# Reordering of the early modulation-weight loads on the sync queue and of the modulation matmuls among the filter spectra and first hyena channels on the tensor engine

A Trainium2 kernel in raw Bass, reviewed for correctness before it was run.

## The reference

~~~python
import math
import jax
import jax.numpy as jnp
from jax import lax
import numpy as np
D_MODEL = 2048
BATCH = 1
SEQ = 128
DEPTH = 1
DEC_BATCH = 1
DEC_SEQ = 256
PAST_LEN = 128
GRID_W = 64
N_HEADS = 16
N_KV_HEADS = 4
HEAD_DIM = D_MODEL // N_HEADS
Q_WIDTH = N_HEADS * HEAD_DIM
KV_WIDTH = N_KV_HEADS * HEAD_DIM
HY_WIDTH = D_MODEL // 2
HY_SHORT_K = 3
HY_EMB_DIM = 33
HY_FILTER_HIDDEN = 64
HY_FAST_DECAY = 0.3
HY_SLOW_DECAY = 1.5
HY_DECAY_TARGET = 1e-2
N_BRANCH = 2
IN_WIDTH = Q_WIDTH + 2 * KV_WIDTH + 3 * HY_WIDTH + N_BRANCH * D_MODEL
N_EXPERTS = 16
EXPERT_FF = D_MODEL // 2
CAPACITY_FACTOR = 2
Q_BLOCK = 128
ROPE_THETA = 10000.0
NORM_EPS = 1e-6
kernel_name = 'hybrid_diffusion_attn_hyena_ec_step'
def rms_norm(x, g):
    xf = x.astype(jnp.float32)
    y = xf * lax.rsqrt(jnp.mean(xf * xf, axis=-1, keepdims=True) + NORM_EPS)
    return (y * g.astype(jnp.float32)).astype(x.dtype)
def modulate(x, shift, scale):
    return x * (1.0 + scale) + shift
def ada_modulation(cond, w_ada, b_ada):
    mod = jax.nn.silu(cond) @ w_ada + b_ada
    return jnp.split(mod[:, None, :], 6, axis=-1)
def axial_rope(x):
    L = x.shape[1]
    n_rows = L // GRID_W
    rows = jnp.repeat(jnp.arange(n_rows, dtype=jnp.float32), GRID_W)
    cols = jnp.tile(jnp.arange(GRID_W, dtype=jnp.float32), n_rows)
    half = HEAD_DIM // 2
    inv_freq = ROPE_THETA ** (-jnp.arange(0, half, 2, dtype=jnp.float32) / half)
    xf = x.astype(jnp.float32)
    def rot(xa, pos):
        ang = pos[:, None] * inv_freq[None, :]
        cos = jnp.cos(ang)[None, :, None, :]
        sin = jnp.sin(ang)[None, :, None, :]
        x1, x2 = jnp.split(xa, 2, axis=-1)
        return jnp.concatenate([x1 * cos - x2 * sin, x2 * cos + x1 * sin], axis=-1)
    out = jnp.concatenate([rot(xf[..., :half], rows), rot(xf[..., half:], cols)], axis=-1)
    return out.astype(x.dtype)
def blocked_attention(q, k, v):
    B, L, H, d = q.shape
    kv = k.shape[2]
    g = H // kv
    nb = L // Q_BLOCK
    qb = q.reshape(B, nb, Q_BLOCK, kv, g, d).transpose(1, 0, 2, 3, 4, 5)
    scale = d ** -0.5
    def one_block(qblk):
        s = jnp.einsum('bqkgd,bskd->bkgqs', qblk, k, preferred_element_type=jnp.float32) * scale
        p = jax.nn.softmax(s, axis=-1).astype(v.dtype)
        return jnp.einsum('bkgqs,bskd->bqkgd', p, v)
    o = lax.map(one_block, qb)
    return o.transpose(1, 0, 2, 3, 4, 5).reshape(B, L, H * d)
def centred_short_conv(u, w, b):
    L = u.shape[1]
    pad = HY_SHORT_K // 2
    up = jnp.pad(u, ((0, 0), (pad, pad), (0, 0)))
    y = b
    for i in range(HY_SHORT_K):
        y = y + up[:, i:i + L] * w[i]
    return y
def hyena_filter(L, f1_w, f1_b, sin_freq, f2_w, f2_b, f3_w):
    f32 = jnp.float32
    t = jnp.linspace(0.0, 1.0, L, dtype=f32)
    bands = (HY_EMB_DIM - 1) // 2
    w = 2.0 * math.pi * jnp.arange(L, dtype=f32) / L
    f = jnp.linspace(1e-4, bands - 1, bands, dtype=f32)
    ang = w[:, None] * f[None, :]
    z = jnp.concatenate([t[:, None], jnp.cos(ang), -jnp.sin(ang)], axis=-1)
    freq = sin_freq.astype(f32)
    h = jnp.sin(freq * (z @ f1_w.astype(f32) + f1_b.astype(f32)))
    h = jnp.sin(freq * (h @ f2_w.astype(f32) + f2_b.astype(f32)))
    h = h @ f3_w.astype(f32)
    max_decay = math.log(HY_DECAY_TARGET) / HY_FAST_DECAY
    min_decay = math.log(HY_DECAY_TARGET) / HY_SLOW_DECAY
    deltas = jnp.abs(jnp.linspace(min_decay, max_decay, HY_WIDTH, dtype=f32))
    decay = jnp.exp(-t[:, None] * deltas[None, :])
    h_fwd = h[:, :HY_WIDTH] * decay
    h_bwd = h[:, HY_WIDTH:] * decay
    return jnp.concatenate([h_fwd, jnp.zeros((1, HY_WIDTH), f32), h_bwd[1:][::-1]], axis=0)
def long_conv(u, h2, skip):
    L = u.shape[1]
    uf = jnp.fft.rfft(u.astype(jnp.float32), n=2 * L, axis=1)
    hf = jnp.fft.rfft(h2, n=2 * L, axis=0)
    y = jnp.fft.irfft(uf * hf[None], n=2 * L, axis=1)[:, :L]
    return (y + u.astype(jnp.float32) * skip.astype(jnp.float32)).astype(u.dtype)
def parallel_mixer(h, p, ctx_k, ctx_v):
    B, L, _ = h.shape
    proj = h @ p['w_in']
    o1 = Q_WIDTH
    o2 = o1 + KV_WIDTH
    o3 = o2 + KV_WIDTH
    o4 = o3 + 3 * HY_WIDTH
    q = rms_norm(proj[..., :o1].reshape(B, L, N_HEADS, HEAD_DIM), p['q_norm_g'])
    k = rms_norm(proj[..., o1:o2].reshape(B, L, N_KV_HEADS, HEAD_DIM), p['k_norm_g'])
    v = proj[..., o2:o3].reshape(B, L, N_KV_HEADS, HEAD_DIM)
    hy = proj[..., o3:o4]
    gate_attn, gate_hy = jnp.split(proj[..., o4:], N_BRANCH, axis=-1)
    if ctx_k is None:
        k_all, v_all = k, v
    else:
        q = axial_rope(q)
        k_all = jnp.concatenate([axial_rope(k), ctx_k.astype(k.dtype)], axis=1)
        v_all = jnp.concatenate([v, ctx_v.astype(v.dtype)], axis=1)
    y_attn = blocked_attention(q, k_all, v_all) @ p['w_attn_o']
    hy = centred_short_conv(hy, p['hy_conv_w'], p['hy_conv_b'])
    x0, x1, vh = jnp.split(hy, 3, axis=-1)
    filt = hyena_filter(L, p['hy_f1_w'], p['hy_f1_b'], p['hy_sin_freq'],
                        p['hy_f2_w'], p['hy_f2_b'], p['hy_f3_w'])
    z = long_conv(vh * x1, filt, p['hy_skip'])
    y_hy = (x0 * z) @ p['w_hy_o']
    merged = jax.nn.sigmoid(gate_attn) * y_attn + jax.nn.sigmoid(gate_hy) * y_hy
    return merged @ p['w_out'], k, v
def expert_choice_ffn(h, p):
    B, L, D = h.shape
    n = B * L
    cap = CAPACITY_FACTOR * n // N_EXPERTS
    xs = h.reshape(n, D)
    aff = jax.nn.softmax((xs @ p['w_router']).astype(jnp.float32), axis=-1)
    g, idx = lax.top_k(aff.T, cap)
    xe = xs[idx]
    a = jnp.einsum('ecd,edf->ecf', xe, p['w_exp_gate'])
    u = jnp.einsum('ecd,edf->ecf', xe, p['w_exp_up'])
    ye = jnp.einsum('ecf,efd->ecd', jax.nn.silu(a) * u, p['w_exp_down']) * g[..., None].astype(h.dtype)
    out = jnp.zeros((n, D), h.dtype).at[idx.reshape(-1)].add(ye.reshape(-1, D))
    return out.reshape(B, L, D)
def trunk_layer(x, mods, p, ctx_k, ctx_v):
    shift1, scale1, gate1, shift2, scale2, gate2 = mods
    h = modulate(rms_norm(x, p['g_pre_mix']), shift1, scale1)
    m, k, v = parallel_mixer(h, p, ctx_k, ctx_v)
    x = x + gate1 * rms_norm(m, p['g_post_mix'])
    h = modulate(rms_norm(x, p['g_pre_ffn']), shift2, scale2)
    f = expert_choice_ffn(h, p)
    x = x + gate2 * rms_norm(f, p['g_post_ffn'])
    return x, k, v
def setup_inputs(seed: int = 0) -> dict:
    key = jax.random.key(seed)
    ks = jax.random.split(key, 32)
    f32 = jnp.float32
    def nrm(k, shape, scale):
        return jax.random.normal(k, shape, f32) * scale
    def gain(k, shape):
        return 1.0 + 0.05 * jax.random.normal(k, shape, f32)
    D = D_MODEL
    H = HY_FILTER_HIDDEN
    return {
        'x_prompt': nrm(ks[0], (BATCH, SEQ, D), 1.0),
        'x_sample': nrm(ks[1], (DEC_BATCH, DEC_SEQ, D), 1.0),
        'cache_k_ctx': nrm(ks[2], (DEC_BATCH, DEPTH, PAST_LEN, N_KV_HEADS, HEAD_DIM), 1.0),
        'cache_v_ctx': nrm(ks[3], (DEC_BATCH, DEPTH, PAST_LEN, N_KV_HEADS, HEAD_DIM), 1.0),
        'c': nrm(ks[4], (DEC_BATCH, D), 1.0),
        'c_ctx': nrm(ks[5], (D,), 1.0),
        'w_ada': nrm(ks[6], (DEPTH, D, 6 * D), 0.2 * D ** -0.5),
        'b_ada': nrm(ks[7], (DEPTH, 6 * D), 0.02),
        'g_pre_mix': gain(ks[8], (DEPTH, D)),
        'g_post_mix': gain(ks[9], (DEPTH, D)),
        'g_pre_ffn': gain(ks[10], (DEPTH, D)),
        'g_post_ffn': gain(ks[11], (DEPTH, D)),
        'w_in': nrm(ks[12], (DEPTH, D, IN_WIDTH), D ** -0.5),
        'q_norm_g': gain(ks[13], (DEPTH, HEAD_DIM)),
        'k_norm_g': gain(ks[14], (DEPTH, HEAD_DIM)),
        'w_attn_o': nrm(ks[15], (DEPTH, Q_WIDTH, D), Q_WIDTH ** -0.5),
        'hy_conv_w': nrm(ks[16], (DEPTH, HY_SHORT_K, 3 * HY_WIDTH), HY_SHORT_K ** -0.5),
        'hy_conv_b': nrm(ks[17], (DEPTH, 3 * HY_WIDTH), 0.02),
        'hy_f1_w': nrm(ks[18], (DEPTH, HY_EMB_DIM, H), HY_EMB_DIM ** -0.5),
        'hy_f1_b': nrm(ks[19], (DEPTH, H), 0.02),
        'hy_sin_freq': gain(ks[20], (DEPTH, H)),
        'hy_f2_w': nrm(ks[21], (DEPTH, H, H), H ** -0.5),
        'hy_f2_b': nrm(ks[22], (DEPTH, H), 0.02),
        'hy_f3_w': nrm(ks[23], (DEPTH, H, 2 * HY_WIDTH), 0.02 * H ** -0.5),
        'hy_skip': nrm(ks[24], (DEPTH, HY_WIDTH), 0.5),
        'w_hy_o': nrm(ks[25], (DEPTH, HY_WIDTH, D), HY_WIDTH ** -0.5),
        'w_out': nrm(ks[26], (DEPTH, D, D), D ** -0.5),
        'w_router': nrm(ks[27], (DEPTH, D, N_EXPERTS), D ** -0.5),
        'w_exp_gate': nrm(ks[28], (DEPTH, N_EXPERTS, D, EXPERT_FF), D ** -0.5),
        'w_exp_up': nrm(ks[29], (DEPTH, N_EXPERTS, D, EXPERT_FF), D ** -0.5),
        'w_exp_down': nrm(ks[30], (DEPTH, N_EXPERTS, EXPERT_FF, D), EXPERT_FF ** -0.5),
    }
def reference(x_prompt, x_sample, cache_k_ctx, cache_v_ctx, c, c_ctx, w_ada, b_ada,
              g_pre_mix, g_post_mix, g_pre_ffn, g_post_ffn, w_in, q_norm_g, k_norm_g,
              w_attn_o, hy_conv_w, hy_conv_b, hy_f1_w, hy_f1_b, hy_sin_freq, hy_f2_w,
              hy_f2_b, hy_f3_w, hy_skip, w_hy_o, w_out, w_router, w_exp_gate, w_exp_up,
              w_exp_down):
    x = x_prompt
    y = x_sample
    new_k = []
    new_v = []
    for l in range(DEPTH):
        p = {
            'g_pre_mix': g_pre_mix[l], 'g_post_mix': g_post_mix[l],
            'g_pre_ffn': g_pre_ffn[l], 'g_post_ffn': g_post_ffn[l],
            'w_in': w_in[l], 'q_norm_g': q_norm_g[l], 'k_norm_g': k_norm_g[l],
            'w_attn_o': w_attn_o[l], 'hy_conv_w': hy_conv_w[l], 'hy_conv_b': hy_conv_b[l],
            'hy_f1_w': hy_f1_w[l], 'hy_f1_b': hy_f1_b[l], 'hy_sin_freq': hy_sin_freq[l],
            'hy_f2_w': hy_f2_w[l], 'hy_f2_b': hy_f2_b[l], 'hy_f3_w': hy_f3_w[l],
            'hy_skip': hy_skip[l], 'w_hy_o': w_hy_o[l], 'w_out': w_out[l],
            'w_router': w_router[l], 'w_exp_gate': w_exp_gate[l],
            'w_exp_up': w_exp_up[l], 'w_exp_down': w_exp_down[l],
        }
        mods_ctx = ada_modulation(c_ctx[None, :], w_ada[l], b_ada[l])
        x, k_ctx, v_ctx = trunk_layer(x, mods_ctx, p, None, None)
        new_k.append(k_ctx)
        new_v.append(v_ctx)
        mods_lat = ada_modulation(c, w_ada[l], b_ada[l])
        y, _, _ = trunk_layer(y, mods_lat, p, cache_k_ctx[:, l], cache_v_ctx[:, l])
    state_k_ctx = jnp.stack(new_k, axis=1)
    state_v_ctx = jnp.stack(new_v, axis=1)
    return (x, y, state_k_ctx, state_v_ctx)
_drawn_inputs = setup_inputs
def setup_inputs(seed=0):
    import zlib
    import numpy as np
    out = dict(_drawn_inputs(seed))
    spreads = {}
    factors = {'cache_k_ctx': 4.871,
     'cache_v_ctx': 3.754,
     'g_post_mix': 6.65,
     'g_post_ffn': 8.0,
     'q_norm_g': 8.0,
     'hy_conv_b': 8.0,
     'hy_f1_w': 3.262,
     'hy_f1_b': 8.0,
     'hy_sin_freq': 8.0,
     'hy_f2_w': 2.798,
     'hy_f2_b': 8.0,
     'hy_f3_w': 3.013}
    for name, (base, spread) in spreads.items():
        noise = np.random.default_rng([zlib.crc32(name.encode()), seed]).standard_normal(out[name].shape)
        drawn = base * np.exp(spread * noise) if base else spread * noise
        out[name] = jnp.asarray(drawn.astype(out[name].dtype))
    for name, factor in factors.items():
        out[name] = (out[name] * factor).astype(out[name].dtype)
    return out
~~~

## The kernel before

This version passed the check below.

Parts that the change does not touch are left out, as marked.

~~~python
from contextlib import ExitStack
import math
import numpy as np
import concourse.bass as bass
from concourse import mybir
F32 = mybir.dt.float32
ALU = mybir.AluOpType
ACT = mybir.ActivationFunctionType
AX_X = mybir.AxisListType.X
ds = bass.ds
P = 128
D = 2048
KT = D // P
NC_ = 512
HK = 8
TC, TL = 128, 256
T = TC + TL
TH = T // 2
MT = T // P
SEG = ((0, TC), (TC, T))
NH, NKV, HD = 16, 4, 128
GRP = NH // NKV
KVW = NKV * HD
HYW = D // 2
HYT = HYW // P
HYH = HYT // 2
PAIRS = range(2, 12)
PAST = 128
NE = 16
FF = D // 2
CAPC, CAPL = 2 * TC // NE, 2 * TL // NE
SLOTS = CAPC + CAPL
EPS = 1e-6
SCALE = HD ** -0.5
HF = 64
HE = 33
MAGIC = 1.5 * 2.0 ** 23
TWO_PI = 2.0 * math.pi
PI_A = 6.28125
PI_B = float(np.float32(np.round((TWO_PI - PI_A) * 2 ** 20) / 2 ** 20))
PI_C = float(np.float32(TWO_PI - PI_A - PI_B))
PI_IN = 3.1415925
ADA_A = 8
PIECES, RELEASES = 24, 21
# ... lines 45 to 48 left out
N_COLS = 296
T_ID, T_SEL2, T_SEL16, T_SLOT = 0, 128, 130, 146
N_TABS = 178
def paired(k):
    return slice(2 * P * (k // 2) + k % 2, 2 * P * (k // 2 + 1), 2)
def build(nc, x_prompt, x_sample, cache_k, cache_v, cols, w_ada, w_in_first, w_in, qk_g, w_attn_o, f1_w, f_vec, f2_w,
# ... lines 55 to 57 left out
    with ctx:
        def sb(name, n):
            return ctx.enter_context(nc.sbuf_tensor(name, [P, n], F32))
        def sem(name):
            return ctx.enter_context(nc.semaphore(name))
# ... lines 63 to 71 left out
        RA, RB, RC = sb("RA", MT * D), sb("RB", MT * D), sb("RC", MT * D)
        RE, RF, RG = sb("RE", 2 * MT * D), sb("RF", 3072), sb("RG", 2048)
        KC = sb("KC", N_COLS + N_TABS)
        MODS = sb("MODS", 192 + 64 + 64)
        SM = sb("SM", 184)
        XX = sb("XX", 3840)
# ... lines 78 to 102 left out
        Z = view(RC, 0, 3, 2, NC_)
# ... lines 104 to 191 left out
        AT = (1, 0, 2)
        TILES = (1, 2, 0)
# ... lines 194 to 197 left out
        PS = ctx.enter_context(nc.psum_tensor("PS", [P, 8, 512], F32))
        HY_B, H0, H1, B_Q0, B_Q, B_S, B_P, B_O = ((4, 5), (2, 3)), (3, 5), (4, 2), 5, 6, (0, 1), (0, 1), 6
        B_T, B_TR1 = (0, 1, 6, 7), (4, 5, 7)
        B_DOWN = ((2, 3), (0, 1), (2, 3), (0, 1))
        A0, A1 = (3, 5), (4, 0)
        MODS_AT = 384
        gate_rows_in = nc.dram_tensor("gate_rows", (2 * KT, P), F32).ap()
        Q_B = (1, 2)
        SEVEN = range(3, 6)
# ... lines 207 to 248 left out
            sem(n) for n in ("lg_mm", "lg_cp", "lg_nat", "lg_sub", "lg_exp", "aff_ready", "aff_tr",
                             "v_ready", "v_tr", "sel_ready", "sel2_ready"))
        gat, gat_lv, gat_ca, gat2, gat2_a = (sem(n) for n in ("gat", "gat_lv", "gat_ca", "gat2", "gat2_a"))
        zeros, sg_ready, sg_cur, sg_tr = (sem(n) for n in ("zeros", "sg_ready", "sg_cur", "sg_tr"))
        facc_zero, xe_st, sc_st, e_silu, e_h, e_htr, e_hT, e_yc, e_sc, e_acc = (
            sem(n) for n in ("facc_zero", "xe_st", "sc_st", "e_silu", "e_h", "e_htr", "e_hT", "e_yc", "e_sc",
                             "e_acc"))
        y_half = sem("y_half")
        sumsq4, diag2_ready, g2_bc, g2_used, y_ready = (
            sem(n) for n in ("sumsq4", "diag2_ready", "g2_bc", "g2_used", "y_ready"))
        IN_QKV = 3 * len(PAIRS)
        IN_HEADS = IN_QKV + 2 * len(SEVEN)
        IN_GA = IN_HEADS + 5 * KT // 2
        IN_OUT = IN_GA + 4 * KT // 2
        MEAN_QK, MEAN_OUT, MEAN_ROUTER, MEAN_Y = 1, 6, 9, 10
        B_HY = ADA_A // 2
        N_QKV = 4 * (B_HY + 6)
        N_GH = N_QKV + 24
        N_GA = N_GH + 20
        N_WO = N_GA + 24
        N_EX = N_WO + 8
        def from_ada(n):
            if N_QKV <= n < N_GH:
                return n % 4 >= 2
            if N_GH <= n < N_GA:
                return (n - N_GH) % 5 in (1, 4)
            if N_GA <= n < N_WO:
                return (n - N_GA) % 3 == 2
            return False
        def no_load(n):
            return N_QKV + 16 <= n < N_GH and n % 4 >= 2
        def arrived(n):
            return 16 * (n // 4) + (0, 16, -16, -16)[n % 4] - (32 if n % 4 >= 2 and n >= N_GH else 0)
        def gate_at(p):
            return N_GH + 5 * (p // 2) + p % 2 * 2
        def hyo_at(p):
            return N_GH + 5 * (p // 2) + 3
        HEAD_UNITS = [("hyena", s_, j) for s_ in PAIRS for j in range(7)]
        HEAD_SUMS = [("hyena", s_, c_) for s_ in PAIRS for c_ in (11, 22, 12)]
        HEAD_UNITS += [("qkv", i_, j) for i_ in SEVEN for j in range(7)]
        HEAD_SUMS += [("qkv", i_, c_) for i_ in SEVEN for c_ in (33, 11, 22, 12)]
        for p_ in range(KT // 2):
            HEAD_UNITS += [("gate", p_, j) for j in range(4 if p_ else 5)]
            HEAD_SUMS += [("gate", p_, 11)]
            if p_:
                HEAD_UNITS += [("proj", p_ - 1, j) for j in range(4, 7)]
                HEAD_SUMS += [("proj", p_ - 1, 22), ("proj", p_ - 1, 12)]
            HEAD_UNITS += [("gate", p_, j) for j in range(4 if p_ else 5, 7)] + [("proj", p_, j) for j in range(4)]
            HEAD_SUMS += [("gate", p_, 22), ("gate", p_, 12), ("proj", p_, 11)]
        HEAD_UNITS += [("proj", KT // 2 - 1, j) for j in range(4, 7)]
        HEAD_SUMS += [("proj", KT // 2 - 1, 22), ("proj", KT // 2 - 1, 12)]
        N_UNITS = len(HEAD_UNITS)
        HEAD_UNITS += [("out", q_, j) for q_ in range(4) for j in range(7)]
        def unit_at(which, p, j):
            return HEAD_UNITS.index((which, p, j)) + 1
        def sum_at(which, p, c):
            return HEAD_SUMS.index((which, p, c)) + 1
        def by_unit(n):
            return qkv_at(3) <= n < N_GA and not from_ada(n) or N_WO <= n < N_WO + 6
        def last_unit(n):
            if n >= N_WO:
                return unit_at("out", (n - N_WO) // 2, 6 if n % 2 else 4)
            if n < N_GH:
                return unit_at("qkv", (n - N_QKV) // 4, 6 if n % 4 else 4)
            c, r = (n - N_GH) // 5, (n - N_GH) % 5
            return unit_at("proj", 2 * c + 1, 6) if r == 3 else unit_at("gate", 2 * c + r // 2, 6)
        def by_pe(n):
            return 4 * B_HY + 2 + sum(not from_ada(i) and not by_unit(i) for i in range(N_QKV, n + 1))
        def by_dve(n):
            return 8 + sum(from_ada(i) and not no_load(i) for i in range(N_QKV, n + 1))
        def qkv_at(i):
            return N_QKV + 4 * i
        QKV_ORDER = (4, 5, 0, 1, 2, 3)
        RING_A, RING_B, RING = [0, 1, 2, 3], [4, 5, 6, 7], [0, 1, 2, 3, 4, 5, 6, 7]
        SUMS, LATENT, CONTEXT, AHEAD, SELS, OUTS, FORMS = [8, 9, 10], [11], [12], [13], [14, 15], [16], [17]
        HOMES = AHEAD + RING_A + SUMS[:1] + FORMS + SUMS[1:] + LATENT + RING_B + CONTEXT + SELS + OUTS + \
            AHEAD + RING_A + SUMS + LATENT + RING_B + CONTEXT + SELS + \
            FORMS + AHEAD + RING_A + LATENT + RING_B + CONTEXT + \
            FORMS + AHEAD + RING_A + LATENT + CONTEXT + FORMS + AHEAD + RING + RING
        def home_of(e, q):
            return HOMES[e * PIECES + q] if e < 3 else q % 8
        def sem_of(home):
            return home if home < 8 else (8, 9, 10, 13, 12, 11, 14, 15, 15, 14)[home - 8]
        def piece_sem(home):
            n = sem_of(home)
            return piece_in[n] if n < 12 else landed[n - 12]
        def before_pieces(home):
            n = sem_of(home)
            return 0 if n < 12 else arrived(N_EX + n - 16)
        def loads_of(e, q):
            mine = [g for g in range(3 * PIECES) if sem_of(home_of(*divmod(g, PIECES))) == sem_of(home_of(e, q))]
            if e >= 3:
                return len(mine) + q // 8 + 1
            g = e * PIECES + q
            other = [h for h in mine if home_of(*divmod(h, PIECES)) != home_of(e, q) and g < h < g + 3]
            return sum(h <= max([g] + other) for h in mine)
        def behind(e, q):
            g = e * PIECES + q
            for d in range(g - 1, -1, -1):
                if home_of(*divmod(d, PIECES)) == home_of(e, q):
                    return divmod(d, PIECES)
        tile = view(ring_t, 0, 4, HK * NC_)
        blk = ctx.enter_context(nc.Block())
        @blk.sync
        def _(sp):
            def turn(b):
                for j in range(4):
                    sp.wait_ge(blocks_used, b * 4 + (j - 3))
                    sp.dma_start(tile[:, j], w_ada[4 * b + j]).then_inc(landed[j], 16)
            sp.dma_start(zf[0:HE, :], zfeat).then_inc(filt_in, 16)
            sp.dma_start(f1[0:HE, :], f1_w).then_inc(filt_in, 16)
            sp.dma_start(f2[0:HF, :], f2_w).then_inc(filt_in, 16)
            sp.dma_start(fv, f_vec).then_inc(filt_in, 16)
            sp.dma_start(xn[:, 0, :], x_prompt).then_inc(x_in, 16)
            for m in range(1, MT):
                sp.dma_start(xn[:, m, :], x_sample[(m - 1) * P:m * P, :]).then_inc(xs_in[m - 1], 16)
            sp.dma_start(f3, f3_w).then_inc(f3_in, 16)
            sp.dma_start(dec[:, 0, :], decay[0]).then_inc(dec_in, 16)
            sp.dma_start(dec[:, 1:3, :], decay[1:3].rearrange("m p d -> p m d")).then_inc(dec_in, 16)
            def rows_of_first(k0, k1):
                return w_in_first[:, k0 * NC_:k1 * NC_].rearrange("p (k n) -> p k n", n=NC_)
            for j in range(4):
                sp.dma_start(tile[:, j], w_ada[j]).then_inc(landed[j], 16)
            sp.wait_ge(tr1, KT)
            sp.dma_start(first_a, rows_of_first(0, 6)).then_inc(first_in, 16)
            sp.dma_start(first_b, rows_of_first(6, 8)).then_inc(first_in, 16)
            turn(1)
            turn(2)
            sp.wait_ge(f_tapmm, 4 * MT)
            sp.dma_start(first_c, rows_of_first(8, 12)).then_inc(third_in, 16)
            turn(3)
            sp.wait_ge(blocks_used, 4 * B_HY - 2)
            sp.dma_start(ring[:, 1, 0:4, :], rows_of_first(12, 16)).then_inc(landed[1], 16)
            def hyena_pair(s):
                if s == 2:
                    sp.wait_ge(blocks_used, 4 * B_HY - 3)
                elif s == 3:
                    sp.wait_ge(blocks_used, 4 * B_HY + 2)
                else:
                    sp.wait_ge(unit, unit_at("hyena", s - 2, 6))
                sp.dma_start(tile[:, s % 2], w_in[12 + s - 2]).then_inc(landed[s % 2], 16)
            def hyena_ada(b, h):
                if b == 8:
                    sp.wait_ge(blocks_used, 4 * B_HY - 1 + h)
                else:
                    sp.wait_ge(ada_used, 2 * (b - 9) + h + 1)
                sp.dma_start(tile[:, 2 + h], w_ada[2 * b + h]).then_inc(landed[2 + h], 16)
            hyena_pair(2)
            hyena_ada(8, 0)
            hyena_ada(8, 1)
            hyena_pair(3)
            hyena_pair(4)
            hyena_ada(9, 0)
            hyena_pair(5)
            hyena_ada(9, 1)
            hyena_pair(6)
            hyena_ada(10, 0)
            hyena_pair(7)
            hyena_pair(8)
            hyena_ada(10, 1)
            hyena_pair(9)
            hyena_ada(11, 0)
            hyena_pair(10)
            hyena_pair(11)
            hyena_ada(11, 1)
            def slot_free(n):
                if N_QKV <= n < N_QKV + 2:
                    sp.wait_ge(unit, unit_at("hyena", 10 + n - N_QKV, 6))
                elif n < N_QKV + 4:
                    sp.wait_ge(ada_used, 7 + n - (N_QKV + 2))
                elif from_ada(n - 4):
                    sp.wait_ge(ada_used, by_dve(n - 4))
                elif n - 4 == N_WO + 6:
                    sp.wait_ge(blocks_used, by_pe(N_WO - 1) + 1)
                elif n - 4 == N_WO + 7:
                    sp.wait_ge(wo_tile, 4)
                elif by_unit(n - 4):
                    sp.wait_ge(unit, last_unit(n - 4))
                else:
                    sp.wait_ge(blocks_used, by_pe(n - 4))
            def load_tile(n, w, i):
                slot_free(n)
                sp.dma_start(tile[:, n % 4], w[i]).then_inc(landed[n % 4], 16)
            def of_qkv(i, h):
                load_tile(qkv_at(i) + h, w_in, 2 * QKV_ORDER[i] + h)
            def of_ada(b, h):
                load_tile(qkv_at(b - 12) + 2 + h, w_ada, 2 * b + h)
            of_qkv(0, 0)
            of_ada(12, 0)
            of_qkv(0, 1)
            of_ada(12, 1)
            of_qkv(1, 0)
            of_ada(13, 0)
            of_qkv(1, 1)
            of_ada(13, 1)
            of_qkv(2, 0)
            of_qkv(2, 1)
            of_ada(14, 0)
            of_qkv(3, 0)
            of_ada(14, 1)
            of_qkv(3, 1)
            of_qkv(4, 0)
            of_ada(15, 0)
            of_qkv(4, 1)
            of_ada(15, 1)
            of_qkv(5, 0)
            of_qkv(5, 1)
            for c in range(4):
                load_tile(N_GH + 5 * c, w_in, 30 + 2 * c)
                load_tile(N_GH + 5 * c + 1, w_ada, 2 * (16 + c))
                load_tile(N_GH + 5 * c + 3, w_hy_o, c)
                load_tile(N_GH + 5 * c + 2, w_in, 30 + 2 * c + 1)
                load_tile(N_GH + 5 * c + 4, w_ada, 2 * (16 + c) + 1)
            for p in range(8):
                load_tile(N_GA + 3 * p, w_in, 22 + p)
                load_tile(N_GA + 3 * p + 1, w_attn_o, p)
                load_tile(N_GA + 3 * p + 2, w_ada, 40 + p)
            def gate_up(e, i):
                return w_gate_up[ds(e * (HK * P) + i * P, P), :]
            def down_rows(e, i):
                return w_down[ds(e * (HYH * P) + i * P, P), :]
            def down_quarter(d, c, r):
                return w_down_last[d, c, r]
            def piece_free(e, q):
                if q < 14:
                    sp.wait_ge(piece_used, e * RELEASES + 2 * (q // 2 + 1))
                elif q < 16:
                    sp.wait_ge(gu_done, 2 * e + 2)
                elif q < 23:
                    sp.wait_ge(piece_used, e * RELEASES + 14 + (q - 15))
                else:
                    sp.wait_ge(down_done, 2 * e + 2)
# ... lines 481 to 572 left out
        def _(pe):
            mm, trp = nc.tensor.matmul, nc.tensor.transpose
            def ada(b, j):
# ... lines 576 to 580 left out
                last.then_inc(blocks_used, 1)
            def ada_quarter(t, j):
                pe.wait_ge(landed[j], t * 16 + 16)
                for k in range(4):
# ... lines 585 to 593 left out
                for j in range(4):
                    last = mm(sums_of(b, 32 * j, 32 * j + 32), picks[:, lo:lo + 32], acc[0][:, paired(j)],
                              start=True, stop=True)
                last.then_inc(cols_done, 1)
            def block_in(n):
                pe.wait_ge(landed[n % 4], arrived(n))
            def first_channels(c, k0, k1):
                for k in range(k0, k1):
                    if k < 6:
                        w = first_a[:, k, :]
                    elif k < 8:
                        w = first_b[:, k - 6, :]
                    elif k < 12:
                        w = first_c[:, k - 8, :]
                    else:
                        w = ring[:, 1, k - 12, :]
                    last = mm(bank(c, T), w[:, c * P:(c + 1) * P], hT[:, k, :], start=k == 0, stop=k == KT - 1)
                return last
            def tokens(n, b0, lhs, free, free_at, done, then):
                for h in range(2):
                    block_in(n + h)
                    for m in range(MT):
                        if h == 0:
                            pe.wait_ge(free, free_at(m))
                        for k in range(HK):
                            last = mm(bank(b0 + m), lhs[:, h * HK + k, m * P:(m + 1) * P],
                                      ring[:, (n + h) % 4, k, :], start=(h == 0 and k == 0),
                                      stop=(h == 1 and k == HK - 1))
                        if m == MT - 1:
                            last.then_inc(blocks_used, 1)
                        elif h == 1:
                            last.then_inc(done, 1)
                        then(h, m)
            pe.wait_ge(filt_in, 64)
            mm(bank(0, T), f1[0:HE, :], zf[0:HE, :], start=True, stop=True).then_inc(f_mm, 1)
            pe.wait_ge(f_sin, 1)
            mm(bank(6, T), f2[0:HF, :], arg[0:HF, :], start=True, stop=True).then_inc(f_mm, 1)
            def filter_taps(n0, n1):
                for n in range(n0, n1):
                    m, rows, half = n // 4, slice(n % 2 * HF, n % 2 * HF + HF), n % 4 // 2
                    if n >= 4:
                        pe.wait_ge(f_taps, n - 3)
                    mm(bank(n % 4), arg[rows, m * P:(m + 1) * P], f3[rows, half * NC_:(half + 1) * NC_],
                       start=True, stop=True).then_inc(f_tapmm, 1)
            pe.wait_ge(f_rev0, 1)
            pe.wait_ge(f3_in, 16)
            filter_taps(0, 4)
            pe.wait_ge(small_in, 32)
            pe.wait_ge(xn1, 2)
            pe.wait_ge(xn1_a, 1)
            for k in range(KT):
                if k >= 3 and k % 2:
                    pe.wait_ge(tr1_v, (k - 3) // 2 + 1)
                elif k >= 3:
                    pe.wait_ge(tr1_a, (k - 3) // 2 + 1)
                for m in range(MT):
                    last = trp(bank(B_TR1[k % 3], P, m * P), xn[:, m, k * P:(k + 1) * P], ident)
                last.then_inc(tr1, 1)
            def ada_part(i, h):
                ada(i, 2 * h)
                ada(i, 2 * h + 1)
            def column_rows(i):
                for which in range(2):
                    pe.wait_ge(rows_copied, 3 * i + which + 1)
                    for j in range(4):
                        last = mm(bank(6, P, p0=32 * j, p1=32 * j + 32), pick2[:, 2 - 2 * which:34 - 2 * which],
                                  (rowbuf, tmp)[which][:, j * P:(j + 1) * P], start=which == 0, stop=which == 1)
                last.then_inc(cols_done, 1)
            def column_turn(i):
                pe.wait_ge(rows_copied, 3 * i + 3)
                if i:
                    pe.wait_ge(mod1_read, i)
                trp(bank(6, P, P), both_rows, ident).then_inc(cols_done, 1)
            def context_spectrum(cs):
                taps = dec if cs == 0 else hN
                for half in range(2):
                    mm(bank(2 * cs + half), fwd_c[:, cs, :], taps[:, 0, half * NC_:(half + 1) * NC_],
                       start=True, stop=True).then_inc(f_dft, 1)
            def latent_spectrum(n):
                taps, cs, hs = dec if n < 2 else hN, n // 2, slice(n % 2 * NC_, (n % 2 + 1) * NC_)
                if n < 2:
                    pe.wait_ge(f_spec_a, n + 1)
                pe.wait_ge(f_spec_v, n + 1)
                for par in range(2):
                    last = mm(bank(2 * (n % 2) + par), fwd_f[:, par, cs, :], taps[:, 1 + par, hs], start=True, stop=True)
                last.then_inc(f_dft, 1)
            pe.wait_ge(cond_ready, 2)
            pe.wait_ge(tr1_v, KT // 2)
            pe.wait_ge(tr1_a, KT // 2)
            filter_taps(4, 8)
            filter_taps(8, 12)
            for j in range(4):
                ada_quarter(0, j)
            pe.wait_ge(one_ready, 3)
            column_rows(0)
            pe.wait_ge(dft_in, 16)
            pe.wait_ge(f_taps, 12)
            pe.wait_ge(f_sumdiff, 1)
            context_spectrum(0)
            column_turn(0)
            context_spectrum(1)
            ada_quarter(1, 0)
            pe.wait_ge(f_sumdiff, MT)
            latent_spectrum(0)
            latent_spectrum(1)
            ada_quarter(1, 1)
            latent_spectrum(2)
            latent_spectrum(3)
            pe.wait_ge(first_in, 32)
            pe.wait_ge(hT_ready, 1)
            for c in range(4):
                pe.wait_ge(f_spec_v, 5 + c // 2)
                first_channels(c, 0, 4)
                if c == 0:
                    ada_quarter(1, 2)
                    ada_quarter(1, 3)
                elif c == 1:
                    column_rows(1)
                elif c == 2:
                    column_turn(1)
            pe.wait_ge(hT_ready, 2)
            for c in range(4):
                first_channels(c, 4, HK)
                if c == 0:
                    ada_part(2, 0)
                elif c == 1:
                    ada_part(2, 1)
                elif c == 2:
                    column_rows(2)
                else:
                    column_turn(2)
            ada_part(3, 0)
            pe.wait_ge(third_in, 16)
            pe.wait_ge(hT_ready, 3)
            for c in range(4):
                first_channels(c, HK, HK + 4)
                if c == 0:
                    ada_part(3, 1)
                elif c == 1:
                    column_rows(3)
                elif c == 2:
                    column_turn(3)
            pe.wait_ge(landed[1], 16 * B_HY + 16)
            pe.wait_ge(hT_ready, 4)
            for c in range(4):
                last = first_channels(c, HK + 4, KT)
                if c < 3:
                    last.then_inc(hy_tile, 1)
            last.then_inc(blocks_used, 2)
            def quarter(n, h, c):
                return lambda k: wide[:, n % 4, h * HK + k, c * P:(c + 1) * P]
            def product(b, w, x, start, kn=HK):
                for k in range(kn):
                    last = mm(bank(b, TH), w(k), x(k), start=start and k == 0, stop=k == kn - 1,
                              skip_group_check=not start)
                return last
            def hyena_units(s):
                n = s % 2
                for j in range(7):
                    if j >= 2:
                        pe.wait_ge(unit_read, unit_at("hyena", s, j - 2))
                    elif s >= 4:
                        pe.wait_ge(unit_read, unit_at("hyena", s - 2, 6 - j))
                    elif s == 3:
                        pe.wait_ge(conv_free, 4)
                    b = HY_B[s % 2][j % 2]
                    if j == 0:
                        pe.wait_ge(landed[n], 16 * (B_HY + s // 2 + n))
                        last = product(b, quarter(n, 0, 0), lambda k: hT[:, k, 0:TH], True)
                    elif j == 1:
                        last = product(b, quarter(n, 1, 0), lambda k: hT[:, HK + k, 0:TH], True)
                    elif j == 2:
                        pe.wait_ge(forms, 1)
                        pe.wait_ge(unit_weights, 3 * (s - 2) + 1)
                        last = product(b, lambda k: f_w2[:, k, :], lambda k: h_s2[:, k, :], False)
                    elif j == 3:
                        last = product(b, lambda k: f_w1[:, k, :], lambda k: h_s1[:, k, :], True)
                    elif j == 4:
                        pe.wait_ge(unit_weights, 3 * (s - 2) + 2)
                        last = product(b, quarter(n, 0, 1), lambda k: f_s3[:, k, :], False)
                    elif j == 5:
                        last = product(b, quarter(n, 1, 1), lambda k: f_s4[:, k, :], False)
                    else:
                        pe.wait_ge(unit_weights, 3 * (s - 2) + 3)
                        last = product(b, quarter(n, 1, 0), lambda k: hT[:, HK + k, TH:T], False)
                    last.then_inc(unit, 1)
            pe.wait_ge(one_ready, 2)
            for s in PAIRS:
                hyena_units(s)
                if s == 5:
                    ada_sums(8)
                elif s == 8:
                    ada_sums(9, acc_b)
            ada_sums(10)
            def u_tokens(half, m, b):
                for c in range(4):
                    tile = (HYT if m else 2 * HYT) + half * 4 + c
                    last = trp(bank(b, P, c * P), hyT[:, tile, m * P:(m + 1) * P], ident)
                last.then_inc(u_tr, 1)
            def u_spectrum(half, j):
                hs = slice(half * NC_, (half + 1) * NC_)
                for cs in range(2):
                    if j == 0:
                        last = mm(bank(3 + cs), fwd_c[:, cs, :], uN[:, 0, hs], start=True, stop=True)
                    else:
                        last = mm(bank(3 + cs), fwd_u[:, cs, (j - 1) * P:j * P], uN[:, 1 + cs, hs], start=True, stop=True)
                last.then_inc(u_dft, 1)
            def inverse(n):
                if n > 0:
                    pe.wait_ge(yh_done, n)
                cc = slice(n % 4 * P, (n % 4 + 1) * P)
                for cs in range(2):
                    mm(bank(5, TC), Z[:, 0, cs, cc], inv_c[:, cs, :], start=cs == 0, stop=cs == 1)
                for q in range(4):
                    last = mm(bank(5, TL, TC), Z[:, 1 + q // 2, q % 2, cc], inv_l[:, q // 2, q % 2, :],
                              start=q == 0, stop=q == 3)
                last.then_inc(z_inv, 1)
            def keys(g, b):
                for m in range(4):
                    src = kcN[:, g * HD:(g + 1) * HD] if m == 3 else kN[:, m, g * HD:(g + 1) * HD]
                    last = trp(bank(b, P, m * P), src, ident)
                last.then_inc(at_trk, 1)
            def queries(h):
                pe.wait_ge(qk_done, 2 + h // 4)
                if h == 1:
                    pe.wait_ge(sums_read, 8)
                elif h > 1:
                    pe.wait_ge(at_oc, h - 1)
                for m in range(MT):
                    last = trp(bank(B_Q if h else B_Q0, P, m * P), qN[h // 4][:, h % 4, m, :], ident)
                last.then_inc(at_trq, 1)
# ... lines 825 to 889 left out
            def qkv_context(i, h):
# ... lines 891 to 897 left out
                if h:
                    last.then_inc(qkv_tile, 1)
            def qkv_units(i, j0, j1):
                n, w = qkv_at(i), IN_QKV + 2 * (i - 3)
                wa, wb = ring[:, n % 4], ring[:, (n + 1) % 4]
                lo, hi = slice(0, 2 * P), slice(2 * P, NC_)
                def part(b, x, w, start):
# ... lines 905 to 907 left out
                    return last
                for j in range(j0, j1):
                    b = Q_B[j % 2]
                    if j >= 2:
# ... lines 912 to 940 left out
            for i in SEVEN:
# ... lines 942 to 944 left out
                beside_qkv(6 * i + 1)
                for r, (j0, j1) in enumerate(((0, 2), (2, 4), (4, 6), (6, 7))):
                    qkv_units(i, j0, j1)
                    beside_qkv(6 * i + 2 + r)
            def scores(h):
# ... lines 950 to 980 left out
            def weights_of(p):
                return early_w if p < 4 else late_w
            def gate_units(p, j0, j1):
                n, w = gate_at(p), weights_of(p)
                for j in range(j0, j1):
                    bank_read("gate", p, j)
                    b = H0[j % 2]
# ... lines 988 to 1007 left out
                    last.then_inc(unit, 1)
            def proj_units(p, j0, j1):
                n, w, c = hyo_at(p), weights_of(p), p % 2 * 2 * P
                def part(h, t):
                    return lambda k: ring[:, n % 4, h * HYH + k, c + t * P:c + (t + 1) * P]
                for j in range(j0, j1):
                    bank_read("proj", p, j)
                    b = H1[j % 2]
# ... lines 1016 to 1153 left out
            def context_half(q, h):
# ... lines 1155 to 1165 left out
                elif q == 3:
                    last.then_inc(blocks_used, 1)
            def out_units(q, j0, j1):
                n, b0, b1 = N_WO + 2 * q, 0 if q == 3 else 4, 1 if q == 3 else 5
                wa, wb = ring[:, n % 4], ring[:, (n + 1) % 4]
                lo, hi = slice(0, 2 * P), slice(2 * P, NC_)
                def part(b, x, w, start):
# ... lines 1173 to 1175 left out
                    return last
                for j in range(j0, j1):
                    if j == 0:
                        if 0 < q < 3:
# ... lines 1180 to 1285 left out
            def scatter(pair, i, m, t):
                if m == 0:
                    pe.wait_ge(e_yc, pair * 4 + (i + 3))
                for u in range(2):
                    n = 2 * t + u
                    pe.wait_ge(e_acc, pair * 12 + (n + 1))
                    mm(bank(4 + n % 3), s_cur[0:64 + SLOTS, m * P:(m + 1) * P],
                       ye[0:64 + SLOTS, 2 * i + u, :], start=True, stop=True).then_inc(e_sc, 1)
            def expert(e, pair=None, turn=None, at=3, rest=None, gates=False):
                first = at == 0
                def beside(t):
# ... lines 1297 to 1340 left out
                beside(4)
                if turn is not None:
                    scatter_matrix(turn)
                between(0)
                for n in range(2):
# ... lines 1346 to 1366 left out
            expert(0, at=0)
            expert(1, at=1, turn=0)
            expert(2, at=2, pair=0)
            expert(3, turn=1, rest=0)
            expert(4, pair=1)
            expert(5, turn=2, rest=8)
            pe.wait_ge(gat2_a, KT)
            with pe.Fori(3, NE // 2 - 2) as p:
                expert(p * 2, pair=p - 1)
                expert(p * 2 + 1, turn=p)
            expert(NE - 4, pair=NE // 2 - 3)
            expert(NE - 3, turn=NE // 2 - 2, gates=True)
            def last_two():
                e, pair = NE - 2, NE // 2 - 1
# ... lines 1381 to 1461 left out
        def _(act):
            A = nc.scalar.activation
# ... lines 1464 to 1520 left out
            def middle_tap(i):
                for j in range(4):
# ... lines 1523 to 1526 left out
                    A(hyT[:, ds(i * 4 + j, 1), :], bank(j, T), ACT.Identity,
                      bias=col[:, ds(i * 4 + (C_CB + j), 1)],
                      scale=col[:, ds(i * 4 + (C_CW + 24 + j), 1)]).then_inc(conv_mid, 1)
            def read_units(which, p, j0, j1):
                if which == "hyena":
                    dst, x, b = [y_f[p % 2][:, 0, :], y_f[p % 2][:, 1, :]], spare_f, HY_B[p % 2]
# ... lines 1533 to 1536 left out
                to = (dst[0][:, 0:TH], x[0], dst[1][:, 0:TH], dst[1][:, TH:T], x[1], x[2], dst[0][:, TH:T])
                for j in range(j0, j1):
                    act.wait_ge(unit, unit_at(which, p, j))
                    if which == "hyena" and j == 0 and p >= 4:
# ... lines 1541 to 1576 left out
            def context_rows(i):
                act.wait_ge(qkv_tile, 6 + i - 2)
                A(qN[i - 2][:, :, 0, :], bank(0).rearrange("p (h d) -> p h d", h=4), ACT.Copy).then_inc(qkv_raw, 1)
            def latent_rows(i, j0, j1):
                q, lo, hi = qN[i - 2], slice(0, 2), slice(2, 4)
                to = (q[:, lo, 1, :], spare_q[0], q[:, hi, 1, :], q[:, hi, 2, :], spare_q[1], spare_q[2], q[:, lo, 2, :])
                for j in range(j0, j1):
                    act.wait_ge(unit, unit_at("qkv", i, j))
                    if j in (1, 4, 5) and i > 3:
# ... lines 1586 to 1796 left out
            def scatter_matrix(p):
                act.wait_ge(sg_tr, p + 1)
                A(s_cur, bank(4, T), ACT.Copy).then_inc(sc_st, 1)
            def expert(e, odd, turn=None, rest=None, first=False):
                if rest is not None:
                    for i in range(5):
                        gathered_rest(rest + i)
                for n in range(2):
# ... lines 1805 to 1807 left out
                    A(act_s[0:SLOTS, :], bank(n, p1=SLOTS), ACT.Silu).then_inc(e_silu, 1)
                if turn is not None:
                    scatter_matrix(turn)
                if rest is not None:
                    for i in range(5, 8):
# ... lines 1813 to 1823 left out
            expert(0, 0, first=True)
            expert(1, 1, turn=0)
            expert(2, 0)
            expert(3, 1, turn=1, rest=0)
            expert(4, 0)
            expert(5, 1, turn=2, rest=8)
            with act.Fori(3, NE // 2 - 1) as p:
                expert(p * 2, 0)
                expert(p * 2 + 1, 1, turn=p)
            def last_two():
                e = NE - 2
# ... lines 1835 to 1990 left out
        def _(dve):
            V = nc.vector
# ... lines 1993 to 2387 left out
            STEPS = (2, 4, 4, 3, 3) + (4,) * 8 + (5, 5, 6)
            STEP_AT = [sum(STEPS[:t]) for t in range(KT + 1)]
# ... lines 2390 to 2971 left out
def kernel(**inputs):
# ... lines 2973 to 2984 left out
    f_vec = np.tile(np.concatenate([a["hy_f1_b"], a["hy_sin_freq"], a["hy_f2_b"]]).T, (2, 1))
# ... lines 2986 to 2989 left out
    ins = [
# ... lines 2991 to 2995 left out
        ("f1_w", np.tile(a["hy_f1_w"][0], (1, 2))), ("f_vec", f_vec), ("f2_w", np.tile(a["hy_f2_w"][0], (1, 2))),
# ... lines 2997 to 3007 left out
    for name, v in ins:
        arrays[f"in_{name}"] = np.ascontiguousarray(v)
        args.append(nc.dram_tensor(f"in_{name}", v.shape, F32, kind="ExternalInput").ap())
    for name, shape in outs:
        args.append(nc.dram_tensor(f"out_{name}", shape, F32, kind="ExternalOutput").ap())
# ... lines 3013 to 3017 left out
~~~

## The change

The change lets the first tile of modulation turn 1 be requested before the first hyena weights, so that `ada_quarter(1, 0)` finds it sooner. On the tensor engine the remaining quarters of turn 1 are spread between the latent spectra and the first channel products. The column work of turn 1 moves later, and the first half of turn 2 is placed before the wait for `hT_ready` 2. The engine then has work while other engines copy rows and modulate the next quarter of `hT`.

~~~diff
--- before.py
+++ after.py
@@ -350,10 +350,10 @@
         tile = view(ring_t, 0, 4, HK * NC_)
         blk = ctx.enter_context(nc.Block())
         @blk.sync
         def _(sp):
-            def turn(b):
-                for j in range(4):
+            def turn(b, j0=0, j1=4):
+                for j in range(j0, j1):
                     sp.wait_ge(blocks_used, b * 4 + (j - 3))
                     sp.dma_start(tile[:, j], w_ada[4 * b + j]).then_inc(landed[j], 16)
             sp.dma_start(zf[0:HE, :], zfeat).then_inc(filt_in, 16)
             sp.dma_start(f1[0:HE, :], f1_w).then_inc(filt_in, 16)
@@ -369,11 +369,12 @@
                 return w_in_first[:, k0 * NC_:k1 * NC_].rearrange("p (k n) -> p k n", n=NC_)
             for j in range(4):
                 sp.dma_start(tile[:, j], w_ada[j]).then_inc(landed[j], 16)
             sp.wait_ge(tr1, KT)
+            turn(1, 0, 1)
             sp.dma_start(first_a, rows_of_first(0, 6)).then_inc(first_in, 16)
             sp.dma_start(first_b, rows_of_first(6, 8)).then_inc(first_in, 16)
-            turn(1)
+            turn(1, 1, 4)
             turn(2)
             sp.wait_ge(f_tapmm, 4 * MT)
             sp.dma_start(first_c, rows_of_first(8, 12)).then_inc(third_in, 16)
             turn(3)
@@ -695,29 +696,26 @@
             ada_quarter(1, 0)
             pe.wait_ge(f_sumdiff, MT)
             latent_spectrum(0)
             latent_spectrum(1)
-            ada_quarter(1, 1)
             latent_spectrum(2)
             latent_spectrum(3)
+            ada_quarter(1, 1)
             pe.wait_ge(first_in, 32)
             pe.wait_ge(hT_ready, 1)
             for c in range(4):
                 pe.wait_ge(f_spec_v, 5 + c // 2)
                 first_channels(c, 0, 4)
-                if c == 0:
-                    ada_quarter(1, 2)
-                    ada_quarter(1, 3)
-                elif c == 1:
+                if c < 2:
+                    ada_quarter(1, c + 2)
+                elif c == 2:
                     column_rows(1)
-                elif c == 2:
-                    column_turn(1)
+            column_turn(1)
+            ada_part(2, 0)
             pe.wait_ge(hT_ready, 2)
             for c in range(4):
                 first_channels(c, 4, HK)
-                if c == 0:
-                    ada_part(2, 0)
-                elif c == 1:
+                if c == 1:
                     ada_part(2, 1)
                 elif c == 2:
                     column_rows(2)
                 else:
~~~

## The check

The check is the build for the chip, then a run in the instruction-level simulator with its race detector on. The run must end, and the outputs must be finite and agree with the reference within bounds. The ways it can end:

A. it passes
B. a data race: two accesses to the same memory (SBUF, PSUM or DRAM) that nothing orders, a PSUM bank conflict among them
C. a semaphore race: a wait that different increments can meet, or an increment or clear that is not ordered with a wait and can change what the wait sees
D. deadlock or hang: instructions wait on each other for ever, whether the build finds the cycle, the simulator stops, or the run times out
E. NaN or inf turns up in an output or on the way
F. wrong values: finite, but they differ from the reference by more than the check allows
G. a read of memory that was never written or still holds another tile's data, or an access out of bounds
H. the build refuses the kernel: no space, an operand or instruction that the hardware rules do not allow, or a check of the builder such as low-precision accumulation
I. the chip stops the program with an error

## The review, before the run

**Sync queue against tensor engine.** `turn(1, 0, 1)` waits `blocks_used >= 4 + 0 - 3 = 1` and now stands ahead of `first_a` and `first_b`.
- Count 1 comes from `ada_quarter(0, 0)`. The tensor engine reaches it after `cond_ready`, `tr1_v`, `tr1_a` and the filter taps.
- Nothing shown on that path waits for `first_in`. Its wait stands after all four latent spectra, and the `f3`, `dec` and turn 0 loads were issued earlier.
- `turn(1, 1, 4)` waits 2, 3, 4 (turn 0). `turn(2)` waits 5 to 8 (turn 1), and `turn(3)` waits 9 to 12.
- Every tile index is still loaded once per turn, so `landed[j]` reaches 32 after turn 1 and 48 after turn 2.

**Order of `blocks_used`.** The modulation calls still run 1.0, 1.1, 1.2, 1.3, 2.0 and so on. Each count therefore still names the same block. `ada_part(2, 0)` needs tiles 0 and 1 of turn 2, whose loads need counts 5 and 6, both earlier in program order.

**Reuse of `first_a`, `first_b` and `first_c`.** The first two still follow `sp.wait_ge(tr1, KT)` and now also count 1. `first_c` still follows `turn(2)` (count 8) and `f_tapmm` 12. Count 8 now comes after more matmuls than before, so that edge is stronger.

**PSUM.** Spectra and `first_channels` use banks 0 to 3, and the column work uses bank 6. The modulation sums already ran while banks 0 to 3 held open groups, so they lie elsewhere.
- `column_rows(1)` waits `rows_copied` 4 and 5 before `ada_part(2, 0)` starts new sums. The old sums have been read by then.
- `column_rows(1)` stays after `hT_ready` 1 and `column_rows(2)` after `hT_ready` 2. By the dataflow, the previous columns in bank 6 have been read by then.
- `column_turn(1)` keeps its waits on `rows_copied` 6 and `mod1_read` 1.
- No `first_mm` newly shares a bank with an open group.

**Edges that were lost.** Count 10 used to follow `hT_ready` 2, because `ada_part(2, 0)` came after `first_channels(0, 4, HK)`. The copy of turn 2's first row block into `rowbuf` may now run while turn 1's columns are still being applied.
- The readers of `rowbuf` and `both_rows` shown are `column_rows(1)` and `column_turn(1)`, both ahead of `ada_part(2, 0)`. The Trainium skill's page "TensorE: Matmul & The Clock Gate" says matmuls start and complete in program order, so count 10 covers them.
- The unchanged code already has this pattern one turn later. `column_turn(2)` is followed at once by `ada_part(3, 0)`, before the wait for `hT_ready` 3.
- `f_dft` for the last two spectra no longer implies `ada_quarter(1, 1)`. A complete row of turn 1 still needs count 8.

**New edges and cycles.** `ada_quarter(1, 1)` now follows the waits for `f_spec_v` 3 and 4. Those stand for reads of spectra already issued and need nothing from turn 1.

`column_rows(1)` now follows `first_channels(2, 0, 4)`, hence `f_spec_v` 6. Before, it needed only 5. This place deserves the least trust. If the engine that raises `f_spec_v` to 6 first copied `both_rows` of turn 1, it would wait for `cols_done` 3 while the tensor engine waited for it.

That engine's code is not shown. However, count 6 reads `latent_spectrum(3)`, issued well before turn 1 finishes, so reading it after turn 1's column copy would be an odd order. The row copies alone (`rows_copied` 4 and 5) remain safe in either order, because `ada_quarter(1, 3)` needs only `f_spec_v` 5.

**Column counts.** `cols_done` still rises as rows 0, turn 0, rows 1, turn 1, rows 2, turn 2. No wait changes meaning.

**Numerics and reads.** Each accumulation keeps its own k order and start flags, and no shape or operand changes. The waits on `hT_ready`, `first_in`, `third_in` and `landed` still guard the same reads.

Chances: A 88%, B 4%, C 1%, D 4%, E 0.5%, F 1%, G 0.5%, H 0.5%, I 0.5%.

Forecast: A.

## The result

The version deadlocked.

~~~text
DeadlockException: Deadlock detected!
simulate(): machine quiescent with 21 timeline(s) still parked — deadlock:
  core 0 I-7283: parked on SemWait { wait: SyncWait { sync_type: semaphore, id: 104, ant_name: Some("blocks_used"), wait_mode: sem_ge_imm, wait_value: Some(12), wait_reg: None }, receive_overhead_ns: 8 }
  core 0 I-7285: parked on DeviceAcquire { device: Engine { engine: Activation, component: WAIT_STAGE }, role: OTHER, parts: DeviceParts { mask: 65535, mode: 0 } }
  core 0 I-7287: parked on DeviceAcquire { device: Engine { engine: Activation, component: WAIT_STAGE }, role: OTHER, parts: DeviceParts { mask: 65535, mode: 0 } }
  core 0 I-8807: parked on SemWait { wait: SyncWait { sync_type: semaphore, id: 111, ant_name: Some("unit_read"), wait_mode: sem_ge_imm, wait_value: Some(2), wait_reg: None }, receive_overhead_ns: 35 }
  core 0 I-8809: parked on DeviceAcquire { device: Engine { engine: Pool, component: WAIT_STAGE }, role: OTHER, parts: DeviceParts { mask: 65535, mode: 0 } }
  core 0 I-8811: parked on DeviceAcquire { device: Engine { engine: Pool, component: WAIT_STAGE }, role: OTHER, parts: DeviceParts { mask: 65535, mode: 0 } }
  core 0 I-8813: parked on DeviceAcquire { device: Engine { engine: Pool, component: WAIT_STAGE }, role: OTHER, parts: DeviceParts { mask: 65535, mode: 0 } }
  core 0 I-8815: parked on DeviceAcquire { device: Engine { engine: Pool, component: WAIT_STAGE }, role: OTHER, parts: DeviceParts { mask: 65535, mode: 0 } }
  core 0 I-8817: parked on DeviceAcquire { device: Engine { engine: Pool, component: WAIT_STAGE }, role: OTHER, parts: DeviceParts { mask: 65535, mode: 0 } }
  core 0 I-8819: parked on DeviceAcquire { device: Engine { engine: Pool, component: WAIT_STAGE }, role: OTHER, parts: DeviceParts { mask: 65535, mode: 0 } }
  core 0 I-8821: parked on DeviceAcquire { device: Engine { engine: Pool, component: WAIT_STAGE }, role: OTHER, parts: DeviceParts { mask: 65535, mode: 0 } }
  core 0 I-8823: parked on DeviceAcquire { device: Engine { engine: Pool, component: WAIT_STAGE }, role: OTHER, parts: DeviceParts { mask: 65535, mode: 0 } }
  core 0 I-8831: parked on DeviceAcquire { device: Engine { engine: Pool, component: ISSUE_QUEUE }, role: OTHER, parts: DeviceParts { mask: 65535, mode: 0 } }
  core 0 I-890: parked on SemWait { wait: SyncWait { sync_type: semaphore, id: 148, ant_name: Some("rows_copied"), wait_mode: sem_ge_imm, wait_value: Some(9), wait_reg: None }, receive_overhead_ns: 12 }
  core 0 I-9233: parked on SemWait { wait: SyncWait {
~~~

## The repair

A later version passed the same check. Against the failing version:

~~~diff
--- before.py
+++ after.py
@@ -712,19 +712,19 @@
             column_turn(1)
             ada_part(2, 0)
             pe.wait_ge(hT_ready, 2)
             for c in range(4):
                 first_channels(c, 4, HK)
                 if c == 1:
                     ada_part(2, 1)
                 elif c == 2:
                     column_rows(2)
-                else:
+                elif c == 3:
                     column_turn(2)
             ada_part(3, 0)
             pe.wait_ge(third_in, 16)
             pe.wait_ge(hT_ready, 3)
             for c in range(4):
                 first_channels(c, HK, HK + 4)
                 if c == 0:
                     ada_part(3, 1)
                 elif c == 1:
~~~

## Why

**The fault.** The loop after `pe.wait_ge(hT_ready, 2)` used to give each of its four trips one branch. Those were `if c == 0:` for `ada_part(2, 0)`, `elif c == 1:` for `ada_part(2, 1)`, `elif c == 2:` for `column_rows(2)`, and `else:` for `column_turn(2)`. The `else:` therefore meant trip 3 only.

The change moved `ada_part(2, 0)` in front of the loop and turned the first test into `if c == 1:`. The `else:` stayed as it was. It now takes trip 0 as well as trip 3.

**Tensor engine order in the failing version:**
1. `column_turn(1)` and `ada_part(2, 0)`.
2. The wait for `hT_ready` 2.
3. Trip 0: `first_channels(0, 4, HK)`, then `column_turn(2)`.
4. Trip 1: `first_channels(1, 4, HK)`, then `ada_part(2, 1)`.
5. Trip 2: `column_rows(2)`.
6. Trip 3: `column_turn(2)` a second time.

**The arithmetic.** `column_turn(2)` begins with `pe.wait_ge(rows_copied, 3 * i + 3)`, which is 9. The tool shows I-890 parked on `rows_copied` with `wait_value: Some(9)`. In the shown tensor code, only `column_turn(2)` makes that wait, since `column_rows(2)` waits for 7 and 8. Trip 0 reaches it first.

Each quarter of a modulation turn adds one to `blocks_used`. Turn 0 gives 1 to 4, turn 1 gives 5 to 8, and `ada_part(2, 0)` gives 9 and 10. Counts 11 and 12 come from `ada_part(2, 1)`, which stands after the parked wait.

**The cycle.** I-7283 is parked on `blocks_used` with `wait_value: Some(12)`. It is not the sync queue, because `turn(3)` waits for 11 before 12 and the count stands at 10. The parked instructions next in number, I-7285 and I-7287, wait for the Activation engine's wait stage. I-7283 is thus most likely the head of that engine's stream.

The tensor engine waits in trip 0 for the copied rows of turn 2. The copying side, most likely I-7283, waits for block 12. Block 12 is in trip 1 of the tensor engine's own stream, so neither can move. The wait on `unit_read` 2, which the parked Pool instructions follow in number, belongs to hyena work that the tensor engine never reached.

**The repair.** Its single changed line makes `else:` into `elif c == 3:`. Trip 0 then runs only `first_channels(0, 4, HK)`, and `column_turn(2)` again follows `ada_part(2, 1)` and `column_rows(2)`. It also removes the extra `column_turn(2)`, which would have added one `cols_done` too many. This is a cure, since no wait or check was loosened.

All the other edits of the change are in the version that passed. These are `turn(1, 0, 1)` ahead of `first_a`, `ada_quarter(1, 1)` after the latent spectra, `ada_quarter(1, 3)` in trip 1, `column_rows(1)` in trip 2, and `column_turn(1)` and `ada_part(2, 0)` before `hT_ready` 2. With the `else:` mended, none of them hangs the kernel.

**Not settled.** The lines that raise `rows_copied` are left out, so which engine gives count 9, and whether it also needs `column_rows(2)` first, is not shown. The message is cut off, so the full list of parked waits is unknown.

## On a chip

A chip would hang as well: the cycle is made of semaphore waits in the program itself, and the tensor engine cannot reach the matmuls that would release it. The Trainium skill's page "Debugging Trainium Hangs" lists an unsatisfiable set of semaphore waits among the causes of kernel hangs, and says an execution that outlives its limit is reported as `NRT_TIMEOUT` or as status 1204. No chip run is shown.

## The review in hindsight

The review missed the fault. The step that went wrong is "`cols_done` still rises as rows 0, turn 0, rows 1, turn 1, rows 2, turn 2. No wait changes meaning." It assumed that the second loop's `else:` still stood for `c == 3`, without listing what each trip now runs.

The printed code was enough to see the misplaced call. The diff removes `if c == 0:` and leaves `else:`, and the line under it in the earlier kernel is `column_turn(2)`. Writing out trip 0 gives `column_turn(2)` ahead of `ada_part(2, 1)`. The wait is `3 * 2 + 3 = 9`, at a point where `blocks_used` can be no more than 10.

The statement that modulation calls keep their order was true, but the column calls were not checked in the same way. The place named as least trusted, `column_rows(1)` behind `f_spec_v` 6, was kept unchanged in the version that passed.

## What to carry to other kernels

When a branch is taken out of an `if`/`elif`/`else` chain inside an unrolled loop, write down what every trip now executes; the freed value falls into the `else`. Do this even when the `else` line does not appear among the changed lines. For each wait that moves earlier in an engine's stream, find the increments that satisfy it and check that none of them depends on work later in that same stream.
